# A change to a kernel

A Trainium2 kernel in Tile. Each change is traced through the code before it is run; then its result is given, and at the end why.

## The inputs

From the reference program:

~~~python
D_MODEL = 1024
BATCH = 1
SEQ = 1024
DEPTH = 1
N_HEADS = 8
HEAD_DIM = 64
ATT_WIDTH = N_HEADS * HEAD_DIM
PATTERNS = ((128, 1), (512, 4), (2048, 16))
SSM_GROUPS = 16
SSM_GROUP_CH = 16
SSM_WIDTH = SSM_GROUPS * SSM_GROUP_CH
SSM_STATE = 64
D_FF = 2048
CONV_W = 3
IN_WIDTH = 3 * ATT_WIDTH + SSM_WIDTH + 2 * D_MODEL
EPS = 1e-6
NEG_INF = -1e30
CHUNK = 128
A_GROUPS = 8
A_WIDTH = 512
A_HEAD = A_WIDTH // A_GROUPS
B_WIDTH = 512
CONV_WIDTH = 3
C_WIDTH = 512
POOL_WINDOWS = (2, 4, 8, 16)
C_GROUP = C_WIDTH // len(POOL_WINDOWS)
IN_TOTAL = 3 * A_WIDTH + 4 * B_WIDTH + 2 * C_WIDTH + 3 * D_MODEL
RMS_EPS = 1e-6
LN_EPS = 1e-5
_first_inputs = second_inputs
_narrow_inputs = second_inputs
_drawn_inputs = setup_inputs
def setup_inputs(seed=0):
    out = dict(first_inputs(seed))
    for name, value in second_inputs(seed + 1).items():
        if name != "x":
            out[name + "_2"] = value
    return out
def setup_inputs(seed=0):
    import zlib
    import numpy as np
    out = dict(_drawn_inputs(seed))
    spreads = {}
    factors = {'g_mix': 8.0,
     'b_gate': 8.0,
     'a_re': 64.0,
     'a_im': 46.8,
     'log_dt': 55.544,
     'b_re': 64.0,
     'b_im': 57.88,
     'c_re': 64.0,
     'c_im': 58.752,
     'b_glu': 8.0,
     'g_ffn': 5.034,
     'b_conv': 7.328}
    for name, (base, spread) in spreads.items():
        noise = np.random.default_rng([zlib.crc32(name.encode()), seed]).standard_normal(out[name].shape)
        drawn = base * np.exp(spread * noise) if base else spread * noise
        out[name] = __import__('jax').numpy.asarray(drawn.astype(out[name].dtype))
    for name, factor in factors.items():
        out[name] = (out[name] * factor).astype(out[name].dtype)
    return out
~~~

## The kernel

This version passes the check below. Parts that the changes do not touch are left out, as marked.

~~~python
import math
import heapq
from contextlib import ExitStack
import numpy as np
import concourse.bass as bass
import concourse.tile as tile
from concourse import mybir
from concourse._compat import with_exitstack
F32 = mybir.dt.float32
F32R = mybir.dt.float32r
I32 = mybir.dt.int32
AF = mybir.ActivationFunctionType
ALU = mybir.AluOpType
D = 1024
S = 1024
NT = 8
EPS = 1e-6
LN_EPS = 1e-5
GC0 = 0.044715
GC1 = 0.7978845608028654
MAGIC = 12582912.0
NSLOT = 50
STRIDE = 1 << 24
TICK = 3413.33
PE0 = 900
HOLD = {"": {"vector": 60, "scalar": 300}, "lastdown": {"vector": 220, "scalar": 30}, "A_v": {"vector": 0, "scalar": 220}, "v": {"vector": 60, "scalar": 300}, "gates": {"vector": 220, "scalar": 0}, "us": {"vector": 220, "scalar": 0}, "qk": {"vector": 220, "scalar": 0}, "attn": {"vector": 60, "scalar": 300}}
LEAD = 300
NLATE = 3
FILLS = (10, 1, 3, 1, 3, 3, 3, 3, 3, 2, 3, 4, 4, 4, 4, 4, 0, 5, 1, 3, 3, 4, 4, 4, 4, 4, 4, 4, 4, 0, 2, 4, 2, 2, 2, 2)
STAGES = (('b', 3), ('c', 4), ('a', 0), ('n', 2))
XL = "avva"
D5 = (3, 6)
X2T = 2
SB = "data"
NSTEP = 3
SA2 = 2
NADA = 4
ADS = "vvvvvvvv"
COLR = 1
ADA_LATE = 8
ADA_AT = tuple(range(30, 30))
NORM = "aavvvaav"
XS = "vpdaaeda"
NWARM = 14
NPRE = 6
NPF = 4
KEEP = 4
ATF = (0, 2, 0, 0, 0, 0, 2, 2, 2, 2)
ATP = (0, 2, 0, 0, 0, 0, 2, 2, 2, 2)
LEADO = 100
FA = 2
LEADD = 150
FLEAD = 120
FAR = ("w_down",)
UPS = list(range(16))
NRR = 6
LEADR = 120
LOPS = 5
NW2 = 9
NO = 6
WPOOL = set([0, 1, 2, 3])
_VEC = {}
_NV = 0
# ... lines 64 to 70 left out
_SSMV = {}
_NS = 0
# ... lines 73 to 78 left out
_RAW = set()
def _items():
    it = []
# ... lines 82 to 87 left out
    for n in range(8 - NLATE):
        it.append(("B", "w_in", n, 1792, 128))
    for n in (0, 4, 1, 5, 2, 6, 3, 7):
        it.append(("B", "w_in", n, 0, 128))
    for n in range(8 - NLATE, 8):
        it.append(("B", "w_in", n, 1792, 128))
    for n in range(8):
        it.append(("Y1", None, n, 0, 0))
    for h in range(2):
        for k in range(4):
            it.append(("A", "w_out", k, 512 * h, 512))
    def raw(w, n, c):
        _RAW.add(len(it))
        it.append(("B", w, n, c, 128))
    for n in UPS[:NPF]:
        raw("w_up", n, 0)
    for n in UPS:
        raw("w_up", n, 0)
        raw("w_up", n, 2048)
    for th in range(2):
        for a in range(8):
            for h in range(2):
                it.append(("A", "w_down", a, 512 * h, 512))
    o = {}
    p = 0
# ... lines 113 to 116 left out
    ps = []
# ... lines 118 to 125 left out
    ps += [(n, "u", n, "za") for n in range(4)]
    for n, a, m, b in ps[:NPRE]:
        raw("w_in_2", n, o[a])
    for i, (n, a, m, b) in enumerate(ps):
        if i == 14:
            it.append(("WP", None, 0, 0, 0))
        raw("w_in_2", n, o[a])
        raw("w_in_2", m, o[b])
    it.append(("WS", None, 0, 0, 0))
    for w in ("w_pb_2", "w_pc_2", "w_pa_2"):
        for n in range(0, 8, 2):
            it.append(("P", w, n, 0, 0))
    for h in range(2):
        for k in range(4):
            it.append(("A", "w_o_2", k, 512 * h, 512))
    return it
_ITEMS = _items()
def _item_cols(i):
    return {"A": 1024, "B": 1024, "U": 1024, "P": 1024, "Y1": 768, "WS": 1024, "WP": 512}[i[0]]
class Plan:
    def __init__(self, nc):
        self.nc = nc
        self.ops = []
        self.hist = {}
        self.tag = {}
        self.cap = {}
        self.group = {}
        self.glim = {}
        self.label = ""
        self.sub = ""
        self.after = ()
        for e in ("tensor", "vector", "scalar", "gpsimd", "sync"):
            setattr(self, e, _Engine(self, e))
    def buffers(self, pool, n):
        self.pool, self.cap["s"] = pool, n
        self.base = pool.tile([128, 1024], F32, tag="s0", name="base")
        self.dt, self.made = {}, {}
    def buffer(self, dt, group=None):
        name = f"s{len(self.dt)}"
        t = bass.AP(self.base.tensor, len(self.dt) * STRIDE, self.base.ap)
        self.tag[name], self.dt[name] = "s", dt
        if group:
            self.group[name] = group
        return t if dt == F32 else t.bitcast(dt)
    def name(self, ap):
        n = ap.tensor.name
        return f"s{ap.offset // STRIDE}" if n == self.base.tensor.name else n
    def placed(self, ap):
        if not isinstance(ap, bass.AP) or ap.tensor.name != self.base.tensor.name:
            return ap
        n = self.name(ap)
        if n not in self.made:
            self.made[n] = self.pool.tile([128, 1024], self.dt[n], tag=f"s{self.place[n]}", name=n)
        t = bass.AP(self.made[n].tensor, ap.offset % STRIDE, ap.ap)
        return t if ap.dtype == t.dtype else t.bitcast(ap.dtype)
    def own(self, t, tag, cap, group=None):
        self.tag[t.tensor.name] = tag
        self.cap[tag] = cap
        if group:
            self.group[t.tensor.name] = group
        return t
    def region(self, ap):
        name, off, dims = self.name(ap), ap.offset % STRIDE, ap.ap
        if name in self.tag and dims[0][0]:
            pitch = dims[0][0]
            p0, c0 = divmod(off, pitch)
            c1 = c0 + 1 + sum(s * (n - 1) for s, n in dims[1:])
            if self.tag[name] in ("mm", "tr"):
                return name, 0, 128, 0, 1024
            return name, p0, p0 + dims[0][1], c0, c1
        return name, 0, 1, off, off + 1 + sum(s * (n - 1) for s, n in dims)
# ... lines 197 to 228 left out
    def columns(self, rhs):
        n = math.prod(rhs.shape[1:])
        return n if rhs.dtype == F32R else 4 * n
# ... lines 232 to 258 left out
    def shared(self, method, kw):
        a = [kw.get("in0"), kw.get("in1")]
        return method in ("tensor_tensor", "scalar_tensor_tensor") and all(
            x is not None and self.tag.get(self.name(x), "s") not in ("mm", "tr") for x in a)
# ... lines 263 to 285 left out
        early = {g: np.zeros(n, np.int32) for g in self.cap}
# ... lines 287 to 411 left out
        return sorted(range(n), key=lambda i: (start[i], i))
    def issue(self):
        for i in self.schedule():
            eng, method, args, kw = self.ops[i][:4]
            args, kw = [self.placed(a) for a in args], {k: self.placed(a) for k, a in kw.items()}
            hook(getattr(getattr(self.nc, eng), method)(*args, **kw), self.ops[i][7] + f"|{self.start[i]:.0f}|{i}")
class _Engine:
    def __init__(self, plan, eng):
        self._plan, self._eng = plan, eng
    def __getattr__(self, method):
        return lambda *a, **k: self._plan.add(self._eng, method, a, k)
def hook(ins, label):
    pass
@with_exitstack
def kernel_body(ctx: ExitStack, tc: tile.TileContext, x, wts, wada, vecs, rows, ssmv, wglu, ttab, iden,
# ... lines 427 to 429 left out
    slots = ctx.enter_context(tc.tile_pool(name="slots", bufs=1))
    nc.buffers(slots, NSLOT)
    cst = ctx.enter_context(tc.tile_pool(name="cst", bufs=1))
    sm = ctx.enter_context(tc.tile_pool(name="sm", bufs=24))
    mmp = ctx.enter_context(tc.tile_pool(name="mmp", bufs=2, space=bass.MemoryType.PSUM))
    trp = ctx.enter_context(tc.tile_pool(name="trp", bufs=4, space=bass.MemoryType.PSUM))
    dram = ctx.enter_context(tc.tile_pool(name="dram", bufs=1, space=bass.MemoryType.DRAM))
    uid = [0]
    nc.glim = {"r": 5, "w": 14, "rr": NRR, "w2": NW2, "o": NO}
    def nm(p):
        uid[0] += 1
        return f"{p}{uid[0]}"
    def slot(p, dt=F32, group=None):
        return nc.buffer(dt, group)
    def raw(g="r"):
        return slot("r", group=g)
    def small(w=8, dt=F32):
        return nc.own(sm.tile([128, w], dt, tag=f"sm{w}", name=nm("sm")), f"sm{w}", 24)
    def mm_ps():
        return nc.own(mmp.tile([128, 1024], F32, tag="mm", name=nm("mm")), "mm", 2)
    def tr_ps():
        return nc.own(trp.tile([128, 512], F32, tag="tr", name=nm("tr")), "tr", 4)
    def dump(key, ap):
        if key in dbg:
            t = nc.gpsimd.dma_start(out=dbg[key], in_=ap)
    vt = nc.own(cst.tile([128, _NV], F32, name="vt"), "cst", 99)
    idn = nc.own(cst.tile([128, 128], F32, name="idn"), "cst", 99)
    ones = nc.own(cst.tile([128, 128], F32, name="ones"), "cst", 99)
    onesr = nc.own(cst.tile([128, 128], F32R, name="onesr"), "cst", 99)
    hb = nc.own(cst.tile([128, 32], F32, name="hb"), "cst", 99)
    mod = nc.own(cst.tile([128, 32], F32, name="mod"), "cst", 99)
    ra2 = nc.own(cst.tile([128, 8], F32, name="ra2"), "cst", 99)
    half = nc.own(cst.tile([128, 2], F32, name="half"), "cst", 99)
    mod1 = nc.own(cst.tile([128, 16], F32, name="mod1"), "cst", 99)
    def vec(n, i=0, w=1):
        o, _ = _VEC[n]
        return vt[:, o + i:o + i + w]
    def dtile(p, n, dt=F32):
        return [dram.tile([128, 1024], dt, name=f"{p}{i}") for i in range(n)]
    v_d = dram.tile([1024, 1024], F32R, name="v_d")
    ga_d = dtile("ga_d", 8)
    gs_d = dtile("gs_d", 8)
    ssm_d = dtile("ssm_d", 4, F32R)
    gt_d = dtile("gt_d", 2)
    h_d = dtile("h_d", 8)
    x2_d = dtile("x2_d", 8)
    o1_d = dtile("o1_d", max(NPF, NPRE))
    f_d = dtile("f_d", 16)
    bb_d = dtile("bb_d", 4)
    cc_d = dtile("cc_d", 4)
    vq_d = dram.tile([128, 4096], F32, name="vq_d")
    g2_d = [dtile(f"g2{i}_d", 8) for i in range(3)]
    def load(o, i, eng=None, lead=LEAD):
        n = len(nc.ops) - lead
        nc.after = (n,) if n > 0 else ()
        (eng or nc.gpsimd).dma_start(out=o, in_=i)
        nc.after = ()
    def load_in(o, i):
        load(o, i, nc.sync)
    def mm(ps, l, r, start, stop):
        nc.tensor.matmul(out=ps, lhsT=l, rhs=r, start=start, stop=stop)
    def act(o, i, f, scale=1.0, bias=0.0, acc=None):
        kw = {}
        if acc is not None:
            kw["accum_out"] = acc
        nc.scalar.activation(out=o, in_=i, func=f, scale=scale, bias=bias, **kw)
    def acopy(o, i, scale=1.0):
        nc.scalar.activation(out=o, in_=i, func=AF.Copy, scale=scale)
    def tt(o, a, b, op):
        nc.vector.tensor_tensor(out=o, in0=a, in1=b, op=op)
    def ts(o, a, s1, s2, op0, op1=None):
        if op1 is None:
            nc.vector.tensor_scalar(out=o, in0=a, scalar1=s1, scalar2=None, op0=op0)
        else:
            nc.vector.tensor_scalar(out=o, in0=a, scalar1=s1, scalar2=s2, op0=op0, op1=op1)
    def stt(o, a, s, b, op0, op1):
        nc.vector.scalar_tensor_tensor(out=o, in0=a, scalar=s, in1=b, op0=op0, op1=op1)
    def f32(ap):
        return ap.bitcast(F32)
    def split(hi, lo, src, scale=None, eng=None):
        if scale is None:
            nc.scalar.copy(out=hi, in_=src)
            (eng or nc.vector).tensor_tensor(out=lo, in0=src, in1=f32(hi), op=ALU.subtract)
        else:
            acopy(hi, src, scale)
            stt(lo, src, scale, f32(hi), ALU.mult, ALU.subtract)
    def rsq(v, h, w):
        y = small(w)
        t = small(w)
        ts(y.bitcast(I32), v.bitcast(I32), 1, None, ALU.logical_shift_right)
        ts(y.bitcast(I32), y.bitcast(I32), -1, 0x5F3759DF, ALU.mult, ALU.add)
        for _ in range(3):
            tt(t, y, y, ALU.mult)
            tt(t, t, h, ALU.mult)
            stt(y, t, 1.5, y, ALU.add, ALU.mult)
        return y
    class Stream:
        def __init__(self, ra, sa):
            self.i = self.d = self.s = 0
            self.ra, self.sa = ra, sa
            self.raw, self.sp = {}, {}
            self.on_pool = WPOOL | set(range(46, 50))
        def dma_to(self, j):
            while self.d <= min(j, len(_ITEMS) - 1):
                late = self.d in _RAW
                t = raw("rr" if late else "r")
                w = _item_cols(_ITEMS[self.d])
                n = len(nc.ops) - (LEADR if late else LEADD)
                nc.after = (n,) if (late or _ITEMS[self.d][1] in FAR) and n > 0 else ()
                nc.sync.dma_start(out=t[:, :w], in_=wts[self.d][:, :w])
                nc.after = ()
                self.raw[self.d] = t
                self.d += 1
        def split_to(self, j):
            while self.s <= min(j, len(_ITEMS) - 1):
                it = _ITEMS[self.s]
                if self.s in _RAW:
                    self.s += 1
                    continue
                self.dma_to(self.s)
                r = self.raw.pop(self.s)
                w = _item_cols(it)
                if it[0] == "WS":
                    rv = r.rearrange("p (g t) -> p g t", g=8)
                    nc.gpsimd.affine_select(out=rv, in_=rv, pattern=[[0, 8], [1, 128]], compare_op=ALU.is_ge,
                                            fill=0.0, base=0, channel_multiplier=-1)
                hi, lo = slot("wh", F32R, group="w"), slot("wl", F32R, group="w")
                nc.scalar.copy(out=hi[:, :w], in_=r[:, :w])
                e = nc.gpsimd if self.s in self.on_pool else nc.vector
                e.tensor_tensor(out=lo[:, :w], in0=r[:, :w], in1=f32(hi[:, :w]), op=ALU.subtract)
                self.sp[self.s] = (hi, lo)
                self.s += 1
        def take(self):
            self.dma_to(self.i + self.ra)
            r = self.raw.pop(self.i)
            self.i += 1
            self.s = max(self.s, self.i)
            return r
        def get(self):
            self.dma_to(self.i + self.ra)
            self.split_to(self.i + self.sa)
            r = self.sp.pop(self.i)
            self.i += 1
            return r
    st = Stream(0, 0)
    def kview(w, k, n):
        return w.rearrange("p (k n) -> p k n", k=k)
    class Act:
        def __init__(self):
            self.full = {}
            self.half = {}
        def get(self, k, t0, t1):
            if k in self.full:
                h, l = self.full[k]
                return h[:, t0:t1], l[:, t0:t1]
            th = t0 // 512
            t = self.half[k, th]
            a, b = t0 - 512 * th, t1 - 512 * th
            return t[:, 0, a:b], t[:, 1, a:b]
    def mmB(ps, w, a, nk, ths=(0, 1)):
        for k in range(nk):
            wh, wl = w(k)
            f, l = k == 0, k == nk - 1
            xs = {th: a.get(k, 512 * th, 512 * th + 512) for th in ths}
            o = {th: ps[:, 512 * th:512 * th + 512] if len(ths) > 1 else ps for th in ths}
            for th in ths:
                mm(o[th], wh, xs[th][0], f, False)
            for th in ths:
                mm(o[th], wh, xs[th][1], False, False)
            for th in ths:
                mm(o[th], wl, xs[th][0], False, l)
    def wB(item):
        h, l = item
        hv, lv = kview(h, 8, 128), kview(l, 8, 128)
        return lambda k: (hv[:, k, :], lv[:, k, :])
    def mmA(ps, xs, ws):
        n = len(xs)
        for k in range(n):
            (xh, xl), (wh, wl) = xs[k], ws[k]
            mm(ps, xh, wh, k == 0, False)
            mm(ps, xh, wl, False, False)
            mm(ps, xl, wh, False, k == n - 1)
    def wA1(item):
        h, l = item
        hv, lv = kview(h, 2, 512), kview(l, 2, 512)
        return [(hv[:, k, :], lv[:, k, :]) for k in range(2)]
    def wA(items):
        return [p for i in items for p in wA1(i)]
    class Seven:
        def __init__(self, nk):
            self.nk, self.p = nk, {}
        def first(self, k, p):
            h, l = slot("sh", F32R), slot("sl", F32R)
            split(h, l, p)
            self.put(k, ("a11", "a12"), h, l)
        def put(self, k, names, h, l):
            for i, n in enumerate(names):
                self.p[n, k] = h[:, 512 * i:512 * i + 512], l[:, 512 * i:512 * i + 512]
        def rest(self, ps, qs):
            lo = lambda t: t[:, 0:512]
            hi = lambda t: t[:, 512:1024]
            ns = [slot("ns") for _ in ps]
            def put(name, k, src, e):
                t = slot("sb", F32R)
                split(lo(t), hi(t), src, None, e)
                self.p[name, k] = lo(t), hi(t)
            v, g = nc.vector, nc.gpsimd
            ks = range(self.nk)
            for k in ks:
# ... lines 639 to 642 left out
                put("s2", k, hi(n), v)
                g.tensor_tensor(out=lo(q), in0=lo(p), in1=lo(q), op=ALU.subtract)
            for k in ks:
                yield
                put("s3", k, lo(qs[k]), g if k < 2 else v)
            for k in ks:
                yield
                put("s1", k, lo(ns[k]), v)
                g.tensor_tensor(out=hi(ps[k]), in0=hi(ps[k]), in1=hi(ns[k]), op=ALU.subtract)
            for k in ks:
                yield
                put("a22", k, hi(qs[k]), v)
            for k in ks:
                yield
                put("s4", k, hi(ps[k]), g)
    class Weights:
        def __init__(self, nk, order):
            self.h, self.w, self.got = 128 * nk, {}, {}
            self.made = self.used = 0
            self.gen = self.make(order)
        def operand(self, key, src):
            h = self.h
            t = slot("wb", F32R, group="w2")
            split(t[:, 0:h], t[:, 512:512 + h], src)
            self.w[key] = t[:, 0:h], t[:, 512:512 + h]
            self.made += 1
        def make(self, order):
            h = self.h
            def pool(o, a, b, op):
                nc.gpsimd.tensor_tensor(out=o, in0=a, in1=b, op=op)
            raws = {}
            for what, key in order:
                if what == "item":
                    self.got[key] = st.get()
                    continue
                if what in ("pair", "early0", "late"):
                    r1 = raws[key] = st.take()
                else:
                    r1 = raws.pop(key)
                b11, b21 = r1[:, 0:h], r1[:, h:2 * h]
                if what == "early1":
                    self.operand((key, "b21"), b21)
                    yield
                    continue
                if what != "late":
                    self.operand((key, "b11"), b11)
                    yield
                    if what == "early0":
                        continue
                r2 = st.take()
                b12, b22 = r2[:, 0:h], r2[:, h:2 * h]
                pool(b12, b22, b12, ALU.subtract)
                pool(b11, b12, b11, ALU.add)
                self.operand((key, "t2"), b11)
                yield
                if what == "pair":
                    self.operand((key, "b21"), b21)
                    yield
                self.operand((key, "t3"), b12)
                yield
                pool(b12, b22, b11, ALU.subtract)
                self.operand((key, "t1"), b12)
                yield
                pool(b21, b21, b11, ALU.subtract)
                self.operand((key, "t4"), b21)
                yield
                self.operand((key, "b22"), b22)
                raws.pop(key)
                yield
        def pop(self, key):
            self.used += 1
            while self.made < self.used + LOPS and next(self.gen, 0) is None:
                pass
            return self.w.pop(key)
    def product(X, W, key, ps, a, b, on):
        wh, wl = W.pop((key, b))
        kw = {"skip_group_check": True} if on else {}
        for k in range(X.nk):
            xh, xl = X.p[a, k]
            c = slice(128 * k, 128 * k + 128)
            for i, (l_, r_) in enumerate(((wh, xh), (wh, xl), (wl, xh))):
                nc.tensor.matmul(out=ps, lhsT=l_[:, c], rhs=r_, start=not on and not k and not i,
                                 stop=k == X.nk - 1 and i == 2, **kw)
    def halves(X, W, key):
        o1 = slot("o1", group="o")
        pa = tr_ps()
        product(X, W, key, pa, "a11", "b11", False)
        nc.scalar.copy(out=o1[:, 512:1024], in_=pa)
        yield o1
        product(X, W, key, pa, "a12", "b21", True)
        nc.scalar.copy(out=o1[:, 0:512], in_=pa)
    def first_halves(X, W, keys, d, keep):
        r, last = [], None
        out = self_out[0] = []
        def close(i, g):
            next(g, None)
            if i >= keep:
                nc.gpsimd.dma_start(out=d[i], in_=r[i])
                out.append(d[i])
            else:
                out.append(r[i])
        for i, key in enumerate(keys):
# ... lines 745 to 754 left out
    def turn(early_, at, rest):
        for n in at:
            for _ in range(n):
                next(early_, None)
            next(rest, None)
        for _ in rest:
            pass
        for _ in early_:
            pass
        return self_out[0]
    def fetch_half(pre, i):
        if len(pre) > i and pre[i].tensor.name not in nc.tag and pre[i].tensor.name != nc.base.tensor.name:
            o = slot("o1", group="o")
            load(o, pre[i], nc.sync, LEADO)
            pre[i] = o
    def early(n):
        o = []
        for i in range(n):
            o += [("early0", i)] + [("early1", i - 1)] * (i > 0)
        return o + [("early1", n - 1)]
    def seven(X, W, key, o1=None):
# ... lines 776 to 796 left out
    def sumsq(junk, src, acc):
        act(junk, src, AF.Square, acc=acc)
    def rstd_of(ss, w, eps=EPS, scale=1.0 / D):
        v, h = small(w), small(w)
        ts(v, ss, scale, eps, ALU.mult, ALU.add)
        ts(h, ss, -0.5 * scale, -0.5 * eps, ALU.mult, ALU.add)
        return rsq(v, h, w)
    def tr_evac(srcs, k, oh, ol, gm, sh=None, style="v"):
        ps = tr_ps()
# ... lines 806 to 824 left out
    MOD = {"gt1": 2, "sc2": 3, "sh2": 4, "gt2": 5}
    cact = nc.own(cst.tile([128, 8], F32, name="cact"), "cst", 99)
# ... lines 827 to 840 left out
    def ada_col1(sec, o, bias):
        a = ada_acc.pop(sec)
        ps = tr_ps()
        for j in range(8):
            mm(ps[:, j:j + 1], a[:, 128 * j:128 * j + 128], ones[:, 0:1], True, True)
        tt(o, ps[:, 0:8], vec(bias, 0, 8), ALU.add)
    def ada_sum(sec):
        a = ada_acc.pop(sec)
        h, l = slot("ah", F32R), slot("al", F32R)
        split(h, l, a)
        for j in range(2):
            c = slice(512 * j, 512 * j + 512)
            ps = tr_ps()
            mm(ps, onesr, h[:, c], True, False)
            mm(ps, onesr, l[:, c], False, True)
            yield j, c, ps
    def ada_col(sec, o, bias):
        if not COLR:
            return ada_col1(sec, o, bias)
        t = slot("ac").rearrange("p (k n) -> p k n", k=8)
        for j, _, ps in ada_sum(sec):
            tt(t[:, 4 * j:4 * j + 4, :], ps.rearrange("p (k n) -> p k n", k=4),
               idn.rearrange("p (o n) -> p o n", o=1).to_broadcast([128, 4, 128]), ALU.mult)
        nc.vector.tensor_reduce(out=o, in_=t, op=ALU.add, axis=mybir.AxisListType.X)
        tt(o, o, vec(bias, 0, 8), ALU.add)
    def ada_row(sec, i):
        b = slot("br")
        load_in(b, rows[i].partition_broadcast(128))
        for _, c, ps in ada_sum(sec):
            tt(b[:, c], ps, b[:, c], ALU.add)
        nc.gpsimd.dma_start(out=gt_d[i], in_=b)
# ... lines 872 to 877 left out
        def s_(n, i=0, w=8):
            o, _ = _SSMV[n]
            return sv[:, o + i:o + i + w]
        def T():
            return small(8)
        def op2(a, b, op):
            o = T()
            tt(o, a, b, op)
            return o
        def mul(a, b):
            return op2(a, b, ALU.mult)
        def add(a, b):
            return op2(a, b, ALU.add)
        def sub(a, b):
            return op2(a, b, ALU.subtract)
        def lin(a, s1, s2):
            o = T()
            ts(o, a, s1, s2, ALU.mult, ALU.add)
            return o
        def fma(a, s, b):
            o = T()
            stt(o, a, s, b, ALU.mult, ALU.add)
            return o
        def rnd(a, s):
            o = T()
            ts(o, a, s, MAGIC, ALU.mult, ALU.add)
            ts(o, o, MAGIC, None, ALU.subtract)
            return o
        def pow2(n):
            o = T()
            ts(o, n, MAGIC + 127.0, None, ALU.add)
            ts(o.bitcast(I32), o.bitcast(I32), 23, None, ALU.logical_shift_left)
            return o
# ... lines 911 to 976 left out
        def cmul(o, a, b):
            t1 = mul(pre(a), pre(b))
            t2 = mul(pim(a), pim(b))
            tt(pre(o), t1, t2, ALU.subtract)
            t1 = mul(pre(a), pim(b))
            t2 = mul(pim(a), pre(b))
            tt(pim(o), t1, t2, ALU.add)
# ... lines 984 to 1012 left out
        def spread(ap):
            return ap.rearrange("p a (o c) -> p a o c", o=1).to_broadcast([128, 8, 8, 16])
# ... lines 1015 to 1020 left out
        def pdb(h):
            return pdv[:, h].rearrange("p a (s o) -> p a s o", o=1).to_broadcast([128, 8, 8, 16])
# ... lines 1023 to 1034 left out
        def pab(h):
            return pav[:, h].rearrange("p a (s o) -> p a s o", o=1).to_broadcast([128, 8, 8, 16])
# ... lines 1037 to 1075 left out
        for src, dst in ((wer, wtr), (wei, wti)):
# ... lines 1077 to 1118 left out
            def at(v, m, i0):
                return v.rearrange("p a (i m) -> p a i m", m=2 * d)[:, :, i0:i0 + w, m]
# ... lines 1121 to 1195 left out
    def gelu2(o, ps, t, view=lambda a: a):
        w = ps.shape[-1]
        a, b = t[:, 0:w], t[:, 512:512 + w]
        act(a, ps, AF.Square)
        ts(a, a, GC0, 1.0, ALU.mult, ALU.add)
        tt(a, a, ps, ALU.mult)
        act(b, a, AF.Tanh, scale=GC1)
        stt(o, view(b), 1.0, view(ps), ALU.add, ALU.mult)
# ... lines 1204 to 1218 left out
    NV = 6
    AHEAD = 4
    XB = "eaepadee"
    XC = "vpaappda"
    MERGE = "000111010120212012022212"
    MERGE = MERGE + "2" * (8 - MERGE.count("2"))
    AFT = 1
# ... lines 1226 to 1229 left out
    DMA = "m0 x0 x2 w0 m1 x4 m2 w1 m3 x6".split()
    AD = ('vvmmvmma', 'mvvvvvvm')
    XN = ('va', 'av', 'av', 'vv')
    TOK = ((0, 4), (4, 6), (6, 8))
    def x_load(t0, t1):
        for t in range(t0, t1):
            a = slot("x")
            nc.sync.dma_start(out=a, in_=x[128 * t:128 * t + 128, :])
            xt.append(a)
# ... lines 1239 to 1254 left out
    def mod1_load(k):
        m1_raw[k] = [slot("r"), slot("r")]
        for i in range(2):
            nc.sync.dma_start(out=m1_raw[k][i], in_=wada[2 * k + i])
# ... lines 1259 to 1285 left out
        ps = tr_ps()
# ... lines 1287 to 1290 left out
    def x_tr(k, g, style):
        nc.sub = f"tr{k}.{g}"
        if g == 0:
            u.full[k] = (slot("uh", F32R), slot("ul", F32R))
        t0, t1 = TOK[g]
        uh, ul = (t[:, 128 * t0:128 * t1] for t in u.full[k])
        tr_evac(xt[t0:t1], k, uh, ul, gm1[:, k:k + 1], m1[:, k, 1:2], style)
    ada_q = [(s_, k) for s_ in ("gt1", "sc2", "sh2", "gt2") for k in range(8)]
    def ada_more(n):
        for _ in range(n):
# ... lines 1301 to 1343 left out
    st.sp[0] = (h, l)
    st.s = 1
# ... lines 1346 to 1365 left out
        for _ in range(AHEAD if (k, g) == (0, 0) else 1):
# ... lines 1367 to 1390 left out
    st.sa = 2
    xs = []
    for gh in range(2):
        ps = mm_ps()
# ... lines 1395 to 1408 left out
    def ssm_step():
        next(ssm, None)
# ... lines 1411 to 1413 left out
        for th in range(2):
# ... lines 1415 to 1439 left out
    for _ in ssm:
        pass
    nc.label = "qk"
    st.sa = 0
# ... lines 1444 to 1446 left out
        for th in range(2):
# ... lines 1448 to 1472 left out
    def fill_gen():
        for n in (1, 5, 2, 6, 3, 7):
            yield from qk_gen(n)
        for n in range(8 - NLATE, 8):
            yield from gate_gen(ga_d, 0, n)
    for n in (0, 4):
        for _ in qk_gen(n):
# ... lines 1480 to 1483 left out
    def load_v(hp):
        if hp < 4:
            vv[hp] = []
            for q in range(2):
                a = slot("vv", F32R).rearrange("p (t c) -> p t c", t=4)
                load(a, v_d[512 * q:512 * q + 512, 256 * hp:256 * hp + 256].rearrange("(t p) c -> p t c", p=128))
                vv[hp].append(a)
# ... lines 1491 to 1498 left out
    def load_t(h):
        if h < 8:
            ttile[h] = slot("tt")
            load_in(ttile[h], ttab[h])
# ... lines 1503 to 1532 left out
    def st_a2(h, qp):
        for j, (p, den, w) in enumerate(p_t[h, qp]):
            rd = small(1)
            nc.vector.reciprocal(out=rd, in_=den)
            by = NORM[w // 128 - 1]
            if by == "a":
                act(p[:, :w], p[:, :w], AF.Identity, scale=rd)
            elif by == "v":
                ts(p[:, :w], p[:, :w], rd, None, ALU.mult)
            else:
                nc.gpsimd.tensor_tensor(out=p[:, :w], in0=p[:, :w], in1=rd.to_broadcast([128, w]), op=ALU.mult)
    def st_b(h, qp):
        (pa, _, _), (pb, _, _) = p_t.pop((h, qp))
# ... lines 1546 to 1574 left out
        ps = tr_ps()[:, 0:256]
# ... lines 1576 to 1607 left out
        for _ in range(FILLS[i] if i < len(FILLS) else 0):
            next(fill, None)
    for _ in fill:
        pass
    st.sa = 2
# ... lines 1613 to 1618 left out
    for k in range(2):
        hi, lo = slot("sh", F32R), slot("sl", F32R)
        load(hi, ssm_d[2 * k])
        load(lo, ssm_d[2 * k + 1])
        sa.full[k] = (hi, lo)
    gts = {}
    def load_g(n):
        if n < 8:
            gts[n] = (slot("ga"), slot("gs"))
            load(gts[n][0], ga_d[n])
            load(gts[n][1], gs_d[n])
    load_g(0)
    me = Act()
    for n in range(8):
        load_g(n + 1)
        h, l = st.get()
        hv, lv = kview(h[:, :768], 6, 128), kview(l[:, :768], 6, 128)
        pa = mm_ps()
        mmB(pa, lambda k: (hv[:, k, :], lv[:, k, :]), att, 4)
        pb = mm_ps()
        mmB(pb, lambda k: (hv[:, 4 + k, :], lv[:, 4 + k, :]), sa, 2)
        g1, g2 = gts.pop(n)
        stt(g1, g1, 1.0, pa, ALU.add, ALU.mult)
        stt(g2, g2, 1.0, pb, ALU.add, ALU.mult)
        tt(g1, g1, g2, ALU.add)
        hi, lo = slot("mh", F32R), slot("ml", F32R)
        split(hi, lo, g1, 0.5)
        dump(f"m{n}", g1)
        me.full[n] = (hi, lo)
# ... lines 1648 to 1652 left out
    def load_x(src, t, c):
        if t < NT:
            xh[t] = slot("xr")
            (load_in if src is xsrc else load)(xh[t][:, 0:512], src(t)[:, 512 * c:512 * c + 512])
    xsrc = lambda t: x[128 * t:128 * t + 128, :]
    def proj_half(a, c, src, dst, row):
        w = wA([st.get() for _ in range(4)])
        load_x(src, 0, c)
        load_x(src, 1, c)
        for t in range(NT):
            load_x(src, t + 2, c)
            o = dst(t)
            xr = xh.pop(t)
            xs = [a.get(k, 128 * t, 128 * t + 128) for k in range(8)]
            if row is None and c and t == NT - 1:
                for c_ in (slice(0, 256), slice(256, 512)):
                    ps = tr_ps()[:, 0:256]
                    mmA(ps, xs, [(h[:, c_], l[:, c_]) for h, l in w])
                    stt(o[:, c_], xr[:, c_], ra2[:, t:t + 1], ps, ALU.mult, ALU.add)
                yield t
                continue
            ps = tr_ps()
            mmA(ps, xs, w)
            if row is None:
                stt(o, xr[:, 0:512], ra2[:, t:t + 1], ps, ALU.mult, ALU.add)
            else:
                tt(o, ps, row[:, 512 * c:512 * c + 512], ALU.mult)
                tt(o, o, xr[:, 0:512], ALU.add)
            yield t
    ha = [slot("ha") for _ in range(4)]
    sqA = small(8)
    hA = lambda t: ha[t // 2][:, 512 * (t % 2):512 * (t % 2) + 512]
    for t in proj_half(me, 0, xsrc, hA, rowt):
        nc.gpsimd.dma_start(out=h_d[t][:, 0:512], in_=hA(t))
        sumsq(slot("jk")[:, 0:512], hA(t), sqA[:, t:t + 1])
    hb_t = {}
    xn = {}
    X, xq, xq2 = Seven(4), {}, {}
    def hB(t):
        hb_t[t] = slot("hb")
        return hb_t[t][:, 512:1024]
    def half_tr(th, k, gm, sh):
        s_ = slot("xq")
        for j, kk in enumerate((k, k + 4)):
            ps = tr_ps()
            for i in range(4):
                nc.tensor.transpose(out=ps[:, 128 * i:128 * i + 128], in_=xn[4 * th + i][:, 128 * kk:128 * kk + 128],
                                    identity=idn)
            o = s_[:, 512 * j:512 * j + 512]
            if j and sh is None:
                ts(o, ps, gm(kk), None, ALU.mult)
            elif j:
                ts(o, ps, gm(kk), sh(kk), ALU.mult, ALU.add)
            elif sh is None:
                act(o, ps, AF.Identity, scale=gm(kk))
            else:
                act(o, ps, AF.Identity, scale=gm(kk), bias=sh(kk))
        if th == 0:
            xq[k] = s_
            X.first(k, s_)
        else:
            xq2[k] = s_
    def u2_tr(th, k):
        half_tr(th, k, lambda i: gm2[:, i:i + 1], lambda i: sh2[:, i:i + 1])
    sq = None
    for t in proj_half(me, 1, xsrc, hB, rowt):
        if t % 4 == 0:
            sq = small(4)
        b = hb_t[t]
        nc.gpsimd.dma_start(out=h_d[t][:, 512:1024], in_=b[:, 512:1024])
        j = t % 4
        sumsq(slot("jk")[:, 0:512], b[:, 512:1024], sq[:, j:j + 1])
        if j == 3:
            tt(sq, sq, sqA[:, t - 3:t + 1], ALU.add)
            r = rstd_of(sq, 4)
            for jj in range(4):
                tt_ = t - 3 + jj
                xn[tt_] = hb_t.pop(tt_)
                act(xn[tt_][:, 0:512], hA(tt_), AF.Identity, scale=r[:, jj:jj + 1])
                ts(xn[tt_][:, 512:1024], xn[tt_][:, 512:1024], r[:, jj:jj + 1], None, ALU.mult)
        if t in (4, 5, 6, 7):
            u2_tr(0, t - 4)
    del me, rowt
    nc.label = "ffn"
    st.sa = 0
    W = Weights(4, early(NPF) + [("late", i) for i in range(NPF)] + [("pair", i) for i in range(NPF, 16)])
    def second_half():
        for k in range(4):
            yield
            u2_tr(1, k)
        yield from X.rest([xq[k] for k in range(4)], [xq2[k] for k in range(4)])
    pre = turn(first_halves(X, W, range(NPF), o1_d, KEEP), ATF, second_half())
    xn.clear()
    xq.clear()
    xq2.clear()
    for i, n in enumerate(UPS):
        fetch_half(pre, 0)
        pa, pv = seven(X, W, i, pre.pop(0) if pre else None)
        cv, th = slot("cv"), slot("th")
        wc = lambda j: vec("w_conv", 16 * j + n)
# ... lines 1753 to 1755 left out
        act(th, cv, AF.Tanh, scale=0.5)
# ... lines 1757 to 1763 left out
    st.sa = 2
# ... lines 1765 to 1767 left out
    hld, ft = {}, {}
    def u3_tr(th, k):
        half_tr(th, k, lambda i: vec("norm_g_2", i), None)
    fr = {}
    def load_f(m):
        if m < 16:
            fr[m] = slot("fr")
            for i in range(2):
                load(fr[m][:, 512 * i:512 * i + 512], f_d[2 * (m % 8) + i][:, 512 * (m // 8):512 * (m // 8) + 512],
                     nc.sync, FLEAD)
    def split_f(m):
        if m < 16:
            r = fr.pop(m)
            for i in range(2):
                t = ft[2 * (m % 8) + i, m // 8] = slot("f", F32R)
                split(t[:, 0:512], t[:, 512:1024], r[:, 512 * i:512 * i + 512])
    def load_h(t):
        if t < NT:
            hld[t] = slot("hl")
            load(hld[t], h_d[t])
    def down_mm(ps, ks, w, t, th):
        c = 128 * (t % 4)
        for k, (wh, wl) in zip(ks, w):
            f = ft[k, th]
            xh_, xl_ = f[:, c:c + 128], f[:, 512 + c:640 + c]
            mm(ps, xh_, wh, k == 0, False)
            mm(ps, xh_, wl, False, False)
            mm(ps, xl_, wh, False, k == 15)
    st.ra = 3
    st.split_to(st.i)
    st.dma_to(st.i + 3)
    for m in range(FA):
        load_f(m)
    for m in range(FA - 1):
        split_f(m)
    for th in range(2):
        full = [mm_ps(), mm_ps()]
        a, b = full
        pt = [[a[:, 0:512], a[:, 512:1024]], [b[:, 0:512], b[:, 512:1024]]] + [[tr_ps(), tr_ps()] for _ in range(2)]
        for c in range(7):
            w = [wA1(st.get()) for _ in range(2)]
            load_f(8 * th + c + FA)
            split_f(8 * th + c + FA - 1)
            for i in range(2):
                k = 2 * c + i
                for j in range(4):
                    for hf in range(2):
                        down_mm(pt[j][hf], (k,), w[hf][i:i + 1], j, th)
                ft.pop((k, th))
        w = [wA1(st.get()) for _ in range(2)]
        sq = small(8)
        if th:
            nc.label = "lastdown"
        else:
            load(g2r, gt_d[1])
            ts(g2r, g2r, 0.5, None, ALU.mult)
            load_in(gfr, rows[2].partition_broadcast(128))
        for n in (0, 1):
            load_h(4 * th + n)
        load_f(8 * th + 7 + FA)
        split_f(8 * th + 7 + FA - 1)
        for j in range(4):
            t = 4 * th + j
            for hf in range(2):
                down_mm(pt[j][hf], (14, 15), w[hf], t, th)
            if j < 2:
# ... lines 1834 to 1857 left out
            nc.gpsimd.dma_start(out=x2_d[4 * th + jj], in_=a)
            if XL[jj] == "a":
                act(n_, a, AF.Identity, scale=rb[:, jj:jj + 1])
            else:
                ts(n_, a, rb[:, jj:jj + 1], None, ALU.mult)
            xn[4 * th + jj] = n_
        if th == 0:
            for k in range(4):
                u3_tr(0, k)
    del g2r, gfr, w, pt, full, a, b
    st.ra = 0
    ft.clear()
    NP = 30
    st.sa = 0
    W = Weights(4, early(NPRE) + [("late", i) for i in range(NPRE)]
                + [("pair", i) for i in range(NPRE, 14)] + [("item", "wp")] + [("pair", i) for i in range(14, NP)])
    def second_half():
        for k in range(4):
            yield
            u3_tr(1, k)
        yield from X.rest([xq[k] for k in range(4)], [xq2[k] for k in range(4)])
    pre = turn(first_halves(X, W, range(NPRE), o1_d, KEEP), ATP, second_half())
    xn.clear()
    xq.clear()
    xq2.clear()
    keys = iter(range(NP))
    def pair():
        fetch_half(pre, 0)
        return seven(X, W, next(keys), pre.pop(0) if pre else None)
    def silu2(x_):
        t = slot("sz")
        act(t, x_, AF.Tanh, scale=0.5)
        stt(x_, t, 1.0, x_, ALU.add, ALU.mult)
    def gelu2s(x_):
        a_ = slot("ge")
        act(a_, x_, AF.Square)
        ts(a_, a_, GC0, 1.0, ALU.mult, ALU.add)
        tt(a_, a_, x_, ALU.mult)
        act(a_, a_, AF.Tanh, scale=GC1)
        stt(x_, a_, 1.0, x_, ALU.add, ALU.mult)
    def gate_pairs(gd):
        for n in range(0, 8, 2):
            for j, g in enumerate(pair()):
                act(g, g, AF.Tanh, scale=0.5)
                nc.gpsimd.dma_start(out=gd[n + j], in_=g)
# ... lines 1903 to 1906 left out
    for _ in range(2):
# ... lines 1908 to 1964 left out
    for _ in ln:
# ... lines 1966 to 1986 left out
        for th in range(2):
# ... lines 1988 to 2006 left out
    st.sa = SA2
    def spilled(src):
        a = Act()
        for k in range(4):
            f = slot("sf")
            load_in(f, src[k])
            hi, lo = slot("bh", F32R), slot("bl", F32R)
            split(hi, lo, f)
            a.full[k] = (hi, lo)
        return a
# ... lines 2017 to 2039 left out
        for th in range(2):
# ... lines 2041 to 2051 left out
    late = []
    def gated(a, gd, last, mid=None):
        g2 = {}
        def gate_in(n):
            if n < 8:
                g2[n] = slot("g2")
                load_in(g2[n], gd[n])
# ... lines 2059 to 2118 left out
def _pack(inp):
# ... lines 2120 to 2123 left out
    for i, (kind, src, a, c, w) in enumerate(_ITEMS):
# ... lines 2125 to 2148 left out
    cols = {
# ... lines 2150 to 2154 left out
        "inv_cnt": np.tile((1.0 / np.arange(1, 17)).astype(f), (128, 1)),
# ... lines 2156 to 2162 left out
    sc = {
# ... lines 2164 to 2168 left out
        "dmask": dm, "d_skip": np.tile(l0("d_skip"), (128, 1)),
# ... lines 2170 to 2179 left out
def kernel(**inputs):
# ... lines 2181 to 2185 left out
    for name, a in _pack(inputs).items():
        a = np.ascontiguousarray(a)
        arrays[f"in_{name}_dram"] = a
        args.append(nc.dram_tensor(f"in_{name}_dram", a.shape, mybir.dt.from_np(a.dtype), kind="ExternalInput").ap())
    args.append(nc.dram_tensor("out_0_dram", (S, D), F32, kind="ExternalOutput").ap())
# ... lines 2191 to 2195 left out
~~~

## The check

Each version is built for the chip and then run in the instruction-level simulator with its race detector on. The run must end, and the outputs must be finite and agree with the reference within bounds. A version can fail by a data race, a semaphore race, a deadlock, NaN or inf, wrong values, a read of memory that it has not written, or a refusal by the build. The simulator fills memory that was never written with NaN and refuses most reads of bytes that still belong to an earlier tile. Tile gives a tile its slot at its first write; tiles of one tag take their slots in the order in which the code first writes them, while other ready work may be reordered; a deadlock over slots is found when the kernel is built.

## Change 1, to the kernel above

~~~diff
--- before.py
+++ after.py
@@ -45,16 +45,22 @@
 NPRE = 6
 NPF = 4
 KEEP = 4
+LATE = ("t2", "t3", "t1", "t4", "b22")
+LEADS = 150
+STY = 1
+STO = 1
+STD = 3
 ATF = (0, 2, 0, 0, 0, 0, 2, 2, 2, 2)
 ATP = (0, 2, 0, 0, 0, 0, 2, 2, 2, 2)
 LEADO = 100
 FA = 2
+NB2 = 3
 LEADD = 150
 FLEAD = 120
 FAR = ("w_down",)
 UPS = list(range(16))
 NRR = 6
-LEADR = 120
+LEADR = 140
 LOPS = 5
 NW2 = 9
 NO = 6
@@ -101,7 +107,7 @@
         it.append(("B", w, n, c, 128))
     for n in UPS[:NPF]:
         raw("w_up", n, 0)
-    for n in UPS:
+    for n in UPS[NPF:]:
         raw("w_up", n, 0)
         raw("w_up", n, 2048)
     for th in range(2):
@@ -129,8 +135,9 @@
     for i, (n, a, m, b) in enumerate(ps):
         if i == 14:
             it.append(("WP", None, 0, 0, 0))
-        raw("w_in_2", n, o[a])
-        raw("w_in_2", m, o[b])
+        if i >= NPRE:
+            raw("w_in_2", n, o[a])
+            raw("w_in_2", m, o[b])
     it.append(("WS", None, 0, 0, 0))
     for w in ("w_pb_2", "w_pc_2", "w_pa_2"):
         for n in range(0, 8, 2):
@@ -138,8 +145,15 @@
     for h in range(2):
         for k in range(4):
             it.append(("A", "w_o_2", k, 512 * h, 512))
-    return it
-_ITEMS = _items()
+    k = len(it)
+    for n in UPS[:NPF]:
+        it.append(("B", "w_up", n, 0, 128))
+        it.append(("B", "w_up", n, 2048, 128))
+    for n, a, m, b in ps[:NPRE]:
+        it.append(("B", "w_in_2", n, o[a], 128))
+        it.append(("B", "w_in_2", m, o[b], 128))
+    return it, k
+_ITEMS, _NITEM = _items()
 def _item_cols(i):
     return {"A": 1024, "B": 1024, "U": 1024, "P": 1024, "Y1": 768, "WS": 1024, "WP": 512}[i[0]]
 class Plan:
@@ -435,7 +449,7 @@
     trp = ctx.enter_context(tc.tile_pool(name="trp", bufs=4, space=bass.MemoryType.PSUM))
     dram = ctx.enter_context(tc.tile_pool(name="dram", bufs=1, space=bass.MemoryType.DRAM))
     uid = [0]
-    nc.glim = {"r": 5, "w": 14, "rr": NRR, "w2": NW2, "o": NO}
+    nc.glim = {"ps": 6, "r": 5, "w": 14, "rr": NRR, "w2": NW2, "o": NO}
     def nm(p):
         uid[0] += 1
         return f"{p}{uid[0]}"
@@ -474,6 +488,7 @@
     h_d = dtile("h_d", 8)
     x2_d = dtile("x2_d", 8)
     o1_d = dtile("o1_d", max(NPF, NPRE))
+    wd_d = [{n: dram.tile([128, 1024], F32R, name=f"wd{i}_{n}") for n in LATE} for i in range(NPF + NPRE)]
     f_d = dtile("f_d", 16)
     bb_d = dtile("bb_d", 4)
     cc_d = dtile("cc_d", 4)
@@ -530,7 +545,7 @@
             self.raw, self.sp = {}, {}
             self.on_pool = WPOOL | set(range(46, 50))
         def dma_to(self, j):
-            while self.d <= min(j, len(_ITEMS) - 1):
+            while self.d <= min(j, _NITEM - 1):
                 late = self.d in _RAW
                 t = raw("rr" if late else "r")
                 w = _item_cols(_ITEMS[self.d])
@@ -541,7 +556,7 @@
                 self.raw[self.d] = t
                 self.d += 1
         def split_to(self, j):
-            while self.s <= min(j, len(_ITEMS) - 1):
+            while self.s <= min(j, _NITEM - 1):
                 it = _ITEMS[self.s]
                 if self.s in _RAW:
                     self.s += 1
@@ -656,8 +671,8 @@
                 yield
                 put("s4", k, hi(ps[k]), g)
     class Weights:
-        def __init__(self, nk, order):
-            self.h, self.w, self.got = 128 * nk, {}, {}
+        def __init__(self, nk, order, base):
+            self.h, self.w, self.got, self.base = 128 * nk, {}, {}, base
             self.made = self.used = 0
             self.gen = self.make(order)
         def operand(self, key, src):
@@ -668,6 +683,11 @@
             self.made += 1
         def make(self, order):
             h = self.h
+            def fetch(key, name):
+                t = slot("wb", F32R, group="w2")
+                load(f32(t), f32(wd_d[self.base + key][name]), nc.sync, LEADS)
+                self.w[key, name] = t[:, 0:h], t[:, 512:512 + h]
+                self.made += 1
             def pool(o, a, b, op):
                 nc.gpsimd.tensor_tensor(out=o, in0=a, in1=b, op=op)
             raws = {}
@@ -675,7 +695,12 @@
                 if what == "item":
                     self.got[key] = st.get()
                     continue
-                if what in ("pair", "early0", "late"):
+                if what == "stored":
+                    for name in LATE:
+                        fetch(key, name)
+                        yield
+                    continue
+                if what in ("pair", "early0"):
                     r1 = raws[key] = st.take()
                 else:
                     r1 = raws.pop(key)
@@ -684,20 +709,18 @@
                     self.operand((key, "b21"), b21)
                     yield
                     continue
-                if what != "late":
-                    self.operand((key, "b11"), b11)
-                    yield
-                    if what == "early0":
-                        continue
+                self.operand((key, "b11"), b11)
+                yield
+                if what == "early0":
+                    continue
                 r2 = st.take()
                 b12, b22 = r2[:, 0:h], r2[:, h:2 * h]
                 pool(b12, b22, b12, ALU.subtract)
                 pool(b11, b12, b11, ALU.add)
                 self.operand((key, "t2"), b11)
                 yield
-                if what == "pair":
-                    self.operand((key, "b21"), b21)
-                    yield
+                self.operand((key, "b21"), b21)
+                yield
                 self.operand((key, "t3"), b12)
                 yield
                 pool(b12, b22, b11, ALU.subtract)
@@ -714,6 +737,31 @@
             while self.made < self.used + LOPS and next(self.gen, 0) is None:
                 pass
             return self.w.pop(key)
+    def store(keys):
+        for key in keys:
+            r = [slot("r", group="ps") for _ in range(2)]
+            for i in range(2):
+                load(r[i], wts[_NITEM + 2 * key + i], nc.sync, LEADS)
+            (b11, b21), (b12, b22) = ((t[:, 0:512], t[:, 512:1024]) for t in r)
+            def put(name, src):
+                t = slot("ws", F32R, group="ps")
+                split(t[:, 0:512], t[:, 512:1024], src)
+                nc.gpsimd.dma_start(out=wd_d[key][name], in_=t)
+            tt(b12, b22, b12, ALU.subtract)
+            tt(b11, b12, b11, ALU.add)
+            yield
+            put("t2", b11)
+            yield
+            put("t3", b12)
+            yield
+            tt(b12, b22, b11, ALU.subtract)
+            put("t1", b12)
+            yield
+            tt(b21, b21, b11, ALU.subtract)
+            put("t4", b21)
+            yield
+            put("b22", b22)
+            yield
     def product(X, W, key, ps, a, b, on):
         wh, wl = W.pop((key, b))
         kw = {"skip_group_check": True} if on else {}
@@ -1629,7 +1677,10 @@
             load(gts[n][1], gs_d[n])
     load_g(0)
     me = Act()
+    stored = store(range(NPF))
     for n in range(8):
+        for _ in range(STY):
+            next(stored, None)
         load_g(n + 1)
         h, l = st.get()
         hv, lv = kview(h[:, :768], 6, 128), kview(l[:, :768], 6, 128)
@@ -1683,6 +1734,8 @@
     sqA = small(8)
     hA = lambda t: ha[t // 2][:, 512 * (t % 2):512 * (t % 2) + 512]
     for t in proj_half(me, 0, xsrc, hA, rowt):
+        for _ in range(STO):
+            next(stored, None)
         nc.gpsimd.dma_start(out=h_d[t][:, 0:512], in_=hA(t))
         sumsq(slot("jk")[:, 0:512], hA(t), sqA[:, t:t + 1])
     hb_t = {}
@@ -1716,6 +1769,8 @@
         half_tr(th, k, lambda i: gm2[:, i:i + 1], lambda i: sh2[:, i:i + 1])
     sq = None
     for t in proj_half(me, 1, xsrc, hB, rowt):
+        for _ in range(STO if t < 7 else 99):
+            next(stored, None)
         if t % 4 == 0:
             sq = small(4)
         b = hb_t[t]
@@ -1735,7 +1790,7 @@
     del me, rowt
     nc.label = "ffn"
     st.sa = 0
-    W = Weights(4, early(NPF) + [("late", i) for i in range(NPF)] + [("pair", i) for i in range(NPF, 16)])
+    W = Weights(4, early(NPF) + [("stored", i) for i in range(NPF)] + [("pair", i) for i in range(NPF, 16)], 0)
     def second_half():
         for k in range(4):
             yield
@@ -1800,20 +1855,39 @@
         load_f(m)
     for m in range(FA - 1):
         split_f(m)
+    stored = store(range(NPF, NPF + NPRE))
     for th in range(2):
         full = [mm_ps(), mm_ps()]
         a, b = full
-        pt = [[a[:, 0:512], a[:, 512:1024]], [b[:, 0:512], b[:, 512:1024]]] + [[tr_ps(), tr_ps()] for _ in range(2)]
-        for c in range(7):
-            w = [wA1(st.get()) for _ in range(2)]
-            load_f(8 * th + c + FA)
-            split_f(8 * th + c + FA - 1)
+        pt = [[a[:, 0:512], a[:, 512:1024]], [b[:, 0:512], b[:, 512:1024]]]
+        ws = {}
+        def part(c, js):
+            if c not in ws:
+                ws[c] = [wA1(st.get()) for _ in range(2)]
+                load_f(8 * th + c + FA)
+                split_f(8 * th + c + FA - 1)
             for i in range(2):
-                k = 2 * c + i
-                for j in range(4):
+                for j in js:
                     for hf in range(2):
-                        down_mm(pt[j][hf], (k,), w[hf][i:i + 1], j, th)
-                ft.pop((k, th))
+                        down_mm(pt[j][hf], (2 * c + i,), ws[c][hf][i:i + 1], j, th)
+        for c in range(NB2 * th):
+            part(c, (0, 1))
+        if th:
+            for k in range(4):
+                u3_tr(0, k)
+        pt += [[tr_ps(), tr_ps()] for _ in range(2)]
+        for c in range(NB2 * th):
+            part(c, (2, 3))
+            ws.pop(c)
+            for i in range(2):
+                ft.pop((2 * c + i, th))
+        for c in range(NB2 * th, 7):
+            for _ in range(99 if th and c > 5 else 4 if th == 0 and c > 1 else 3 if c > 1 else 0):
+                next(stored, None)
+            part(c, range(4))
+            ws.pop(c)
+            for i in range(2):
+                ft.pop((2 * c + i, th))
         w = [wA1(st.get()) for _ in range(2)]
         sq = small(8)
         if th:
@@ -1861,16 +1935,13 @@
             else:
                 ts(n_, a, rb[:, jj:jj + 1], None, ALU.mult)
             xn[4 * th + jj] = n_
-        if th == 0:
-            for k in range(4):
-                u3_tr(0, k)
     del g2r, gfr, w, pt, full, a, b
     st.ra = 0
     ft.clear()
     NP = 30
     st.sa = 0
-    W = Weights(4, early(NPRE) + [("late", i) for i in range(NPRE)]
-                + [("pair", i) for i in range(NPRE, 14)] + [("item", "wp")] + [("pair", i) for i in range(14, NP)])
+    W = Weights(4, early(NPRE) + [("stored", i) for i in range(NPRE)]
+                + [("pair", i) for i in range(NPRE, 14)] + [("item", "wp")] + [("pair", i) for i in range(14, NP)], NPF)
     def second_half():
         for k in range(4):
             yield
~~~

### Trace

1. Hunks in order.
 - Constants: LATE, LEADS, STY, STO, STD and NB2 are new; LEADR goes from 120 to 140.
 - `_items`: the first NPF `w_up` pairs and first NPRE `w_in_2` pairs leave the stream and are appended after index `_NITEM`.
 - `glim` gains "ps": 6. `wd_d` adds ten dicts of five F32R DRAM tiles [128,1024].
 - `dma_to` and `split_to` are bounded by `_NITEM`.
 - `Weights`: a `base`, a `fetch`, and kind "stored" replaces "late".
 - New generator `store`, stepped in the Y1 loop, both `w_out` halves and the down loop.
 - Down loop: `part`, a split first half of th=1 for j 0,1 and then 2,3; `u3_tr(0, k)` moves from the end of th=0 into th=1.

2. Stream against consumers, ffn. Does each `st.take()` still meet its item? The stream holds 4 raw items (column 0 of n=0..3), then pairs for n=4..15. `early(4)` gives early0 0, early0 1, early1 0, ..., early1 3. Each early0 takes one item and returns before `r2`; each early1 pops `raws`. That is 4 takes. "stored" takes none. ("pair",4) takes n=4 column 0, yields b11, then takes column 2048. The last is ("pair",15): 4+24 items, equal to the stream. In `make`, an early0 key stays in `raws` until its early1, so `raws.pop(key)` finds it.

3. Stream, second block. 6 raw items come first, then `if i >= NPRE` pairs 6..13, WP at i == 14, then 14..29. The order list is early(6), stored 0..5, pairs 6..13, ("item","wp"), pairs 14..29. They agree, and `if i == 14` is tested before the pair is appended, as before.

4. Tail items. `k = len(it)` is taken after the `w_o_2` items, so `_NITEM + 2*key + i` reads: key 0 gives +0,+1 (`w_up` n=0, columns 0 and 2048); key 3 gives +6,+7; key 4 gives +8,+9, the first `w_in_2` pair; key 9 gives +18,+19. `_items` appends 8 and then 12, total 20, so the last index is the last element. `_pack` prints `enumerate(_ITEMS)`, which covers them; most of its body and part of `kernel` are left out. The kind is "B" with width 128, the same tuple `raw` appends, so the columns 0:512 and 512:1024 carry the same halves that `make` calls b11 and b21.

5. Arithmetic in `store`. Old order: b12 = b22-b12; b11 = b12+b11; t2 = b11; t3 = b12; b12 = b22-b11 for t1; b21 = b21-b11 for t4; then b22. `store` does these in that order, on Vector instead of GpSimd. Could t3 read b12 after it becomes t1? `put("t3", b12)` is traced before `tt(b12, b22, b11, ...)`, and Tile tracks the write after read. The in-place `tt` has identical input and output ranges, not a shifted overlap. The Trainium skill's VectorE page gives its partial-overlap warning to the single-source 2-port mode, which `tensor_tensor` lacks.

6. Is every `wd_d` tile written before it is fetched? A key has six yields: after the sums, then t2, t3, t1, t4, b22. Four keys need 24 steps. Y1 gives 8, the first half 8, t=0..6 of the second 7: 23. At t=7, 99 calls end it, before `W = Weights(...)` of ffn exists. Six keys need 36: th=0 c=2..6 gives 20, th=1 c=3,4,5 gives 9, and c=6 gives 99. Both finish before their consumer. `wd_d[self.base + key]` reads 0..3 with base 0 and 4..9 with base NPF = 4; the names that `store` puts are those in LATE.

7. Are the DMAs legal? The store is F32R to F32R on `nc.gpsimd`. The Trainium skill's DMA page says a float32r destination always counts as a cast and that casts need the GpSimd queue, so this one sits on the right queue. The fetch runs on `nc.sync`, which would be refused with F32R, but `load(f32(t), f32(wd_d[...][name]), nc.sync, LEADS)` views both ends as F32, a plain copy. `placed` rebuilds the tile as F32R and ends in `t.bitcast(ap.dtype)`, so the F32 view survives. The bytes are the rounded hi and lo written by `split`, hence unchanged. Whether the builder wants an F32R-typed writer before an F32R matmul is not shown by any printed line; it remains a risk, not a finding.

8. Ordering through DRAM. The write (gpsimd queue) and read (sync queue) go to different queues, and the DMA page says only the completion semaphore orders them. Both name the same Tile DRAM tile; `name` relies on a bitcast keeping `ap.tensor.name`, as it already does for slots. Tile therefore sees the write before the read. `region` returns the same name and extents for both, since F32 and F32R are both four bytes.

9. Operand order. `fetch` yields t2, t3, t1, t4, b22, the order "late" made them. Each raises `made`, and `pop` stops at `used + LOPS`, so the w2 demand matches before. `seven` is partly left out, but its keys were already these names.

10. Down loop, th=0. NB2*0 = 0, so both early loops are empty and `pt` gains four tr tiles at once. c=0..6 call `part(c, range(4))`: ws[c] is got, `load_f(c+2)`, `split_f(c+1)`, then i, j, hf in the old order, then the ft pops. At c=0, ft[0,0] and ft[1,0] come from the initial `split_f(0)`. The tail still does k=14,15 with `split_f(8)`.

11. Down loop, th=1. c=0,1,2 run j 0,1 on the two mm tiles; c=2 does `split_f(11)`, so k=0..7 exist. Then j 2,3 run with `c in ws`, taking no new item, and ft is popped only there. c=3 gets the next item. For j=2, `start` is set at k=0, in its own bank (512 fp32 fill 2 KiB), and nothing else starts in that bank before k=15.

12. tr tiles. u3_tr(0,k) needs eight tr tiles in turn, before `pt += [[tr_ps(), tr_ps()] ...]`. Would four held accumulators starve them? They are traced after the transposes, so in the traced order the eight are evacuated first. The xn[0..3] they read were made at the end of th=0 and stay until `xn.clear()`. X.first for half 0 is still traced before `first_halves`.

13. Group "w", limit 14. By c=2 of th=1, ws holds 3 × 2 × 2 = 12 buffers, and `st.sa = 2` splits two further items, four more: 16. Is that a cycle? Item 6 takes the last two. To stay within the limit, item 7 needs ws[0] freed, which needs the c=0 matmuls on j 2,3. Those read ws[0], f tiles and tr banks, none waiting on item 7. The plan reorders ops, so item 7 can simply wait; `schedule` is partly left out.

14. Group "ps", limit 6. One key holds two raws and passing `ws` tiles, each freed after its store DMA; two keys' raws plus two `ws` are four. In proj_half 1 at t=7 only the last put of key 3 remains, so crowding there with me, hb and xq adds little. The total against NSLOT cannot be formed, as `schedule` decides prefetch.

15. Names. `part` reads `th`, `pt` and `ws` at call time; `del ... pt, full, a, b` follows the last call, and `w` is still bound by the tail. STD is unused.

16. Weighing: no step ends in a fault. The riskiest access is the F32-view fetch of `wd_d` into matmul operands; step 6's exhaustion by the 99 calls and Tile's tracking close the order, with the slot pressure of the th=1 reordering next. The forecast is a pass.

Verdict before the run: it passes the check (chance of passing: 82 in 100).

### Result

The version passed the check. It also gave the right result on a Trainium2 chip.

## Why change 1 passed

A near version produced NaN or inf:

~~~text
NonfiniteError: wd8_t1_169 has 131072 nan elements, 100%
~~~

From that version to this one:

~~~diff
--- before.py
+++ after.py
@@ -1883,5 +1883,5 @@
                 ft.pop((2 * c + i, th))
         for c in range(NB2 * th, 7):
-            for _ in range(STD if c > 1 else 0):
+            for _ in range(99 if th and c > 5 else 4 if th == 0 and c > 1 else 3 if c > 1 else 0):
                 next(stored, None)
             part(c, range(4))
~~~

The easiest place to break was the step count of the second `store`. Each key needs six `next` calls: the sums, then t2, t3, t1, t4 and b22. `store(range(NPF, NPF + NPRE))` covers keys 4 to 9, so 36 calls are needed before the stored fetches. The line that supplies them is `for _ in range(99 if th and c > 5 else 4 if th == 0 and c > 1 else 3 if c > 1 else 0)`. It gives 20 calls for th=0 (c=2..6) and 9 for th=1 (c=3..5), and at c=6 the 99 finishes the remaining 7.

The near version used `STD if c > 1 else 0` with STD = 3. Because th=1 starts at `NB2 * th`, that makes 15 + 12 = 27 calls. Keys 4 to 7 use 24, and the last three give key 8 its sums, t2 and t3. The first tile never written is therefore t1 of key 8, which the message names: `wd8_t1_169`, 131072 NaN elements, all of 128 × 1024. The generator was abandoned and `fetch` read the tile anyway.

The rule comes from the code (the step count) and from the checker's stated NaN fill, as the message shows. The chip run of the passing version was right.

The trace in hindsight. Step 6 decided it: 36 steps, 20 + 9 + the 99 at c=6, finished before the consumer. The near version confirms that this count is the live risk.

Step 14 is false: "two keys' raws plus two `ws` are four". Two keys hold four raws, so with two `ws` they make six, exactly the limit of "ps".

Steps 13 and 14 rested on the left-out `schedule`, step 4 partly on left-out `_pack` and `kernel`, step 9 on partly left-out `seven`. The result settles the doubts of step 7 (here the F32-view fetch, a DMA from the DRAM tiles `wd_d`, feeding F32R matmuls is accepted), step 13 (no deadlock over the 16 demanded "w" buffers) and step 14 (space).

To carry over. When a generator that writes buffers is stepped from inside other loops, count its yields against the `next` calls with the loops' real start indices, and check that a final call exhausts it before the first read.
